# A change to a kernel

A Trainium2 kernel in raw Bass. Each change is traced through the code before it is run; then its result is given, and at the end why.

## The inputs

From the reference program:

~~~python
D_MODEL = 1024
BATCH = 1
SEQ = 256
DEPTH = 2
DEC_BATCH = 8
DEC_SEQ = 8
PAST_LEN = 2048
PAGE_SIZE = 128
MIX_W = D_MODEL
GROUP_W = MIX_W // 4
HEAD_DIM = 64
N_HEADS = GROUP_W // HEAD_DIM
RWKV_DECAY_RANK = 32
RWKV_ICL_RANK = 32
RWKV_GATE_RANK = 64
RWKV_GN_EPS = 64e-5
RWKV_COLS = 3 * GROUP_W + RWKV_DECAY_RANK + RWKV_ICL_RANK + RWKV_GATE_RANK
CONV_K = 4
RG_BLOCKS = N_HEADS
RG_BLOCK_W = GROUP_W // RG_BLOCKS
RG_C = 8.0
RG_COLS = 2 * GROUP_W
GDN_COLS = 4 * GROUP_W + 2 * N_HEADS
GLA_DK = HEAD_DIM // 2
GLA_GATE_RANK = 16
GLA_TAU = 16.0
GLA_COLS = 2 * N_HEADS * GLA_DK + 2 * GROUP_W + GLA_GATE_RANK
IN_COLS = RWKV_COLS + RG_COLS + GDN_COLS + GLA_COLS
D_FF = ((8 * D_MODEL // 3 + 127) // 128) * 128
CHUNK = 64
NORM_EPS = 1e-6
IN_SPLITS = [RWKV_COLS, RWKV_COLS + RG_COLS, RWKV_COLS + RG_COLS + GDN_COLS]
GDN_SPLITS = [3 * GROUP_W, 4 * GROUP_W, 4 * GROUP_W + N_HEADS]
kernel_name = 'hybrid_rwkv7_rglru_gdn_gla_macaron_step'
F32 = jnp.float32
~~~

The reference program's inputs, by name, type and shape:

~~~text
x_prompt: float32 [1, 256, 1024]
x_sample: float32 [8, 8, 1024]
state_rwkv_shift: float32 [2, 8, 896]
state_rwkv_wkv: float32 [2, 8, 4, 64, 64]
state_rglru_conv: float32 [2, 8, 3, 256]
state_rglru_h: float32 [2, 8, 256]
state_gdn_conv: float32 [2, 8, 3, 768]
state_gdn_S: float32 [2, 8, 4, 64, 64]
state_gla_S: float32 [2, 8, 4, 32, 64]
norm_ffn1: float32 [2, 1024]
ffn1_gate: float32 [2, 1024, 2816]
ffn1_up: float32 [2, 1024, 2816]
ffn1_down: float32 [2, 2816, 1024]
norm_mix: float32 [2, 1024]
w_in: float32 [2, 1024, 3224]
w_out: float32 [2, 1024, 1024]
rwkv_mu: float32 [2, 896]
rwkv_w0: float32 [2, 256]
rwkv_w2: float32 [2, 32, 256]
rwkv_a0: float32 [2, 256]
rwkv_a2: float32 [2, 32, 256]
rwkv_g2: float32 [2, 64, 256]
rwkv_k_k: float32 [2, 256]
rwkv_k_a: float32 [2, 256]
rwkv_r_k: float32 [2, 4, 64]
rwkv_ln_w: float32 [2, 256]
rwkv_ln_b: float32 [2, 256]
rg_conv_w: float32 [2, 4, 256]
rg_conv_b: float32 [2, 256]
rg_wa: float32 [2, 4, 64, 64]
rg_ba: float32 [2, 256]
rg_wx: float32 [2, 4, 64, 64]
rg_bx: float32 [2, 256]
rg_lambda: float32 [2, 256]
gdn_conv_w: float32 [2, 4, 768]
gdn_A_log: float32 [2, 4]
gdn_dt_bias: float32 [2, 4]
gdn_norm_w: float32 [2, 64]
gla_g2: float32 [2, 16, 128]
gla_gb: float32 [2, 128]
gla_norm_w: float32 [2, 64]
norm_ffn2: float32 [2, 1024]
ffn2_gate: float32 [2, 1024, 2816]
ffn2_up: float32 [2, 1024, 2816]
ffn2_down: float32 [2, 2816, 1024]
norm_final: float32 [1024]
~~~

## The kernel

This version passes the check below. Parts that the changes do not touch are left out, as marked.

~~~python
from contextlib import ExitStack
import numpy as np
import concourse.bass as bass
from concourse import mybir
F32, F32R, U32 = mybir.dt.float32, mybir.dt.float32r, mybir.dt.uint32
ACT = mybir.ActivationFunctionType
ALU = mybir.AluOpType
D, DEPTH, SEQ, DECB, DECT = 1024, 2, 256, 8, 8
TOK = SEQ + DECB * DECT
GW, HD, NH, DK = 256, 64, 4, 32
CH = 64
NC = TOK // CH
DEC = NC - 1
FF = 2816
KT, FT = D // 128, FF // 128
# ... lines 16 to 20 left out
RING = 4
FFN_UNITS = 3 * FT
IN_TILES = 26
IN0 = FFN_UNITS
# ... lines 25 to 31 stand in the diff
T_RW, T_GDN, T_SMALL, T_Z, T_GLA, T_GT, T_RG, T_RGG = 0, 7, 13, 14, 16, 20, 22, 24
TILE_COL = ([128 * i for i in range(7)] + [GDN0 + 128 * i for i in range(6)] + [None]
            + [GDN0 + 3 * GW + 128 * i for i in range(2)] + [GLA0 + 128 * i for i in range(6)]
            + [RG0 + 128 * i for i in range(4)])
def columns(spec):
    at, out = 0, {}
# ... lines 38 to 41 left out
PAR, PARN = columns([
    ("n1", 8), ("nm", 8), ("n2", 8), ("mu", 7), ("w0", 2), ("a0", 2), ("kk", 2), ("ka", 2), ("rk", 2),
# ... lines 44 to 46 left out
CST, CSTN = columns([
    ("hones", 128), ("ones", 128), ("tri", 256),
    ("lev", 7 * 64), ("cmask", TOK), ("seqm", 8), ("e6", 1), ("e12", 1), ("gne", 1),
    ("one", 1), ("nf", 8)])
SIN, SINN = columns([("shift", 7 * 8), ("rgc", 2 * 8 * 3), ("h", 2 * 8), ("gc", 6 * 8 * 3)])
SOUT, SOUTN = columns([("shift", 7 * 9), ("rgc", 2 * 9 * 3), ("h", 2 * 9), ("gc", 6 * 9 * 3)])
MST, MSTN = columns([("rw", 2 * NSEQ * 64), ("gdn", 2 * NSEQ * 64), ("gla", NSEQ * 64)])
# ... lines 54 to 68 stand in the diff
    "R0_mm": 2, "R0T": 2, "rR_mm": 5, "gR_mm": 5, "rR": 5,
    "gR": 5, "rU_mm": 5, "gU_mm": 5, "rU": 5, "gU": 5, "rM_mm": 4, "gM_mm": 4, "rM": 8, "gM": 8, "out_mm": 3,
    "yo": 3, "yo_dec": 3, "ysq0": 1, "ysq1": 1, "ysq2": 1, "yrs": 2, "mean_mm": 1, "mean_read": 1, "var_mm": 3, "VM": 6, "dec_mm": 3,
    "dec_decay": 3, "dec_add": 3,
}
V_STEPS, A_STEPS, G_STEPS = 114, 34, 17
class Signal:
    def __init__(self, ctx, nc, name, n=1):
# ... lines 77 to 94 stand in the diff
            return ctx.enter_context(nc.sbuf_tensor(name, shape, dt))
        def signal(name, n=1):
            s = Signal(ctx, nc, name, n)
            signals.append(s)
            return s
        signals = []
        x = sb("x", [128, KT, TOK])
        xh = sb("xh", [128, KT, TOK], F32R)
        xl = sb("xl", [128, KT, TOK], F32R)
        raw = sb("raw", [128, RING, 1024])
        wh = sb("wh", [128, RING, 1024], F32R)
        wl = sb("wl", [128, RING, 1024], F32R)
        pr = sb("pr", [128, PARN])
# ... lines 108 to 115 left out
        with nc.sbuf_tensor("hid_h", [128, FT, TOK], F32R) as hid_h, \
                nc.sbuf_tensor("hid_l", [128, FT, TOK], F32R) as hid_l, \
# ... lines 118 to 120 left out
        ps = ctx.enter_context(nc.psum_tensor("ps", [128, 8, 512], F32))
# ... lines 122 to 124 left out
        def P(name, i=0, n=1):
            return pr[:, PAR[name][0] + i:PAR[name][0] + i + n]
        def C(name, i=0, n=None):
            at, w = CST[name]
            return cs[:, at + i:at + i + (w if n is None else n)]
        PT = "q (p t) -> q p t"
        CP = "q (c p t) -> q c p t"
# ... lines 132 to 136 left out
        gz, eG, kbe, qe = (A(u, 640, PT, p=2) for u in (24, 26, 28, 30))
        KQ = A(32, 1280, "q (c p k t) -> q c p k t", c=NC, p=2, k=2)
# ... lines 139 to 145 left out
        xm = A(60, 7 * TOK, PT, p=7)
        sg, cum, Pinv = (A(u, 640, PT, p=2) for u in (67, 69, 71))
        Pprev, kmod, bPi, kPi, bL, kL, kk = (A(u, 640, PT, p=2) for u in (26, 28, 30, 32, 34, 36, 38))
        ra, rsq, rtm = (A(u, 640, PT, p=2) for u in (52, 54, 56))
        gcp = A(73, 6 * CVP, PT, p=6)
        cq = A(52, 6 * TOK, PT, p=6)
        gsq = A(64, 4 * TOK, PT, p=4)
        Gb, Gd, kd, vb = (A(u, 640, PT, p=2) for u in (62, 78, 74, 76))
        E = A(64, 640, CP, c=NC, p=2)
        EM = A(66, 1280, "q (c p k t) -> q c p k t", c=NC, p=2, k=2)
        kq = A(70, 1280, "q (c p k t) -> q c p k t", c=NC, p=2, k=2)
        Gc = tiny[:, 0:10].rearrange("q (c p) -> q c p", c=NC)
# ... lines 158 to 161 left out
        lB, lE, lkd, ltm = (A(u, 320) for u in (78, 61, 66, 67))
        lqs, lks = [A(62, 320), A(63, 320)], [A(64, 320), A(65, 320)]
# ... lines 164 to 176 left out
        nsq = A(49, 8 * TOK, PT, p=8)
# ... lines 178 to 187 left out
        tri = C("tri").rearrange("q (d k t) -> q d k t", d=2, k=2)
        lev = C("lev").rearrange("q (l t) -> q l t", l=7)
        sel = P("glag", 0, 256).rearrange("q (p m) -> q p m", p=2)
        wrg = [P("wa", 0, 128).rearrange("q (p m) -> q p m", p=2), P("wx", 0, 128).rearrange("q (p m) -> q p m", p=2)]
        half = [slice(0, 64), slice(64, 128)]
        I64 = [lev[half[b], 0, :] for b in range(2)]
        def seqs(v, pad, first=0, n=DECT):
            at = (pad + SEQ) if pad else SEQ
            flat = v[..., at:at + DECB * (DECT + pad)]
            if len(v.shape) == 2:
                return flat.rearrange("q (s t) -> q s t", s=DECB)[:, :, first:first + n]
            return flat.rearrange("q p (s t) -> q p s t", s=DECB)[:, :, :, first:first + n]
        def chunked(v):
            return v.rearrange("q p (c t) -> q c p t", c=NC)
        def splits(layer, first, count, split, eng):
            with eng.Fori(0, count // RING) as i:
                for k in range(RING):
# ... lines 205 to 210 stand in the diff
                ps[:, bank:8, :].rearrange("q b t -> q (b t)")
            return flat[:, lo * w:hi * w].rearrange("q (u t) -> q u t", u=hi - lo)
        DEC_BANK = (6, 4, 3)
# ... lines 214 to 220 stand in the diff
        v_step, a_step, g_step = signal("v_step", V_STEPS), signal("a_step", A_STEPS), signal("g_step", G_STEPS)
        sq_ready, xh_ready, xl_ready, x_new = (signal(n, 24) for n in ("sq_ready", "xh_ready", "xl_ready", "x_new"))
        sum_mm, rstd_ready = signal("sum_mm", 3), signal("rstd_ready", 3)
# ... lines 224 to 230 stand in the diff
            eng.wait_ge(s.sem, value).then_inc(passed.sem, 1)
        def plain(eng, s, value):
            eng.wait_ge(s.sem, value)
# ... lines 234 to 282 stand in the diff
                return pe.matmul(out, b, rh, start=False, stop=stop)
            def wsl(s, k):
                return wh[:, s, k * 128:(k + 1) * 128], wl[:, s, k * 128:(k + 1) * 128]
# ... lines 286 to 307 stand in the diff
            def ffn(layer, f):
                base = f * FFN2
# ... lines 310 to 316 stand in the diff
                        gate_up(i, m)
                on(pe, layer, hl_ready, f * FT + FT - 3)
                on(pe, layer, gu_read, f * FT + FT - 1)
                def down(k, i=0, start=False, stop=False):
                    n = base + 2 * FT + k
                    pe.wait_ge(lo_ready.sem, layer * UNITS + i * RING + n + 1)
                    at = bass.ds(i * RING + k, 1)
                    rh = hid_h[:, at, :].rearrange("q a t -> q (a t)")
                    rl = hid_l[:, at, :].rearrange("q a t -> q (a t)")
# ... lines 326 to 332 stand in the diff
                with pe.Fori(0, (FT - 2) // RING) as i:
                    for k in range(1, 1 + RING):
                        down(k, i)
                down(FT - 1, stop=True)
# ... lines 337 to 344 left out
            def lora(layer):
                on(pe, layer, "lora_in")
                lo = P("lora", 0, 256)
                for rows, bank in ((slice(0, 32), 2), (slice(32, 64), 4), (slice(64, 128), 6)):
                    for p in range(2):
                        ins = pe.matmul(ps[:, bank + p, 0:TOK], lo[rows, p * 128:p * 128 + 128], xm[rows, 6, :], start=True, stop=True)
                    put(ins, "lora_mm")
            def rw_sums(layer):
                on(pe, layer, "sg")
                on(pe, layer, "kk_sq")
# ... lines 355 to 383 left out
            def rw_rows(layer):
# ... lines 385 to 415 left out
            def gdn_rows(layer):
# ... lines 417 to 577 left out
            def head_squares(layer, g):
                on(pe, layer, f"ysq{g}")
                on(pe, layer, "yo_dec", g + 1)
                for p in range(2):
                    ins = pe.matmul(ps[:, 2 * g + p, 0:TOK], C("hones"), ysq[g][:, p, :], start=True, stop=True)
                put(ins, "var_mm")
            def dec_states(layer, g):
# ... lines 585 to 590 left out
                for p in range(2):
                    for b in range(2):
# ... lines 593 to 601 left out
                            ins = pe.matmul(o, gkdt[half[b], DEC, p, :], um, start=True, stop=True)
                        else:
# ... lines 604 to 611 stand in the diff
                    on(pe, layer, in_read, m - 1 if m >= RING + 2 else m - 3)
                    tile_mm(layer, IN0 + m, m % 2)
# ... lines 614 to 624 left out
                gdn_rows(layer)
# ... lines 626 to 661 left out
                for m in range(KT):
                    if m in DEC_BANK:
                        on(pe, layer, "dec_add", DEC_BANK.index(m) + 1)
                    tile_mm(layer, OUT0 + m, m)
                ffn(layer, 1)
            for k in range(KT):
                pe.wait_ge(sq_ready.sem, DEPTH * 24 + k + 1)
                ins = pe.matmul(ps[:, 7, 0:TOK], C("ones"), nsq[:, k, :], start=(k == 0), stop=(k == KT - 1))
            ins.then_inc(sum_mm.sem, 1)
        @block.scalar
        def _(act):
# ... lines 673 to 683 stand in the diff
                act.wait_ge(sum_mm.sem, layer * 3 + which + 1)
                st(act.activation(lnt[:], ps[:, 7, 0:TOK], ACT.Ln, bias=C("e6"), scale=1.0 / D))
                st.settle()
                act.activation(rstd[:], lnt[:], ACT.Exp, scale=-0.5).then_inc(rstd_ready.sem, 1)
            def ffn(layer, f):
                base = f * FFN2
                def gate(m, i):
                    t = layer * 2 * FT + f * FT + i * 2 + m
                    split_hi(layer, base + RING + 2 * m, i)
                    act.wait_ge(gs_ready.sem, t + 1)
                    act.activation(gus[:, m, :], gus[:, m, :], ACT.Silu).then_inc(sil_ready.sem, 1)
                    split_hi(layer, base + RING + 2 * m + 1, i)
                    act.wait_ge(act_ready.sem, t + 1)
                    at = bass.ds(i * 2 + m, 1)
                    act.activation(hid_h[:, at, :].rearrange("q a t -> q (a t)"), gus[:, m, :], ACT.Copy).then_inc(hh_ready.sem, 1)
# ... lines 699 to 718 stand in the diff
                norm_split(layer, 1, "nm")
                rms(layer, 1)
                for m in range(9):
                    split_hi(layer, IN0 + RING + m)
                on(act, layer, "xm")
                st(act.activation(xm[0:32, 6, :], xm[0:32, 6, :], ACT.Tanh))
                say(act.activation(xm[64:128, 6, :], xm[64:128, 6, :], ACT.Sigmoid), "lora_in")
                for m in range(9, 13):
                    split_hi(layer, IN0 + RING + m)
                on(act, layer, "lora_mm", 1)
                for p in range(2):
                    say(act.activation(sg[:, p, :], ps[:, 2 + p, 0:TOK], ACT.Sigmoid, bias=P("w0", p)), "sg")
                on(act, layer, "lora_mm", 2)
                on(act, layer, "shift_kept")
                for p in range(2):
                    say(act.activation(ra[:, p, :], ps[:, 4 + p, 0:TOK], ACT.Sigmoid, bias=P("a0", p)), "ra")
                on(act, layer, "lora_mm", 3)
                for p in range(2):
                    say(act.activation(rw_g[:, p, :], ps[:, 6 + p, 0:TOK], ACT.Copy), "rw_gc")
                for m in range(13, 17):
                    split_hi(layer, IN0 + RING + m)
# ... lines 740 to 873 left out
                st(act.activation(ysq[0][:], ps[:, 0:2, 0:TOK], ACT.Ln, bias=C("gne"), scale=1.0 / HD))
                on(act, layer, "var_mm", 3)
                st(act.activation(ysq_12[:], ps[:, 2:6, 0:TOK], ACT.Ln, bias=C("e6"), scale=1.0 / HD))
                st.settle()
                say(act.activation(ysq[0][:], ysq[0][:], ACT.Exp, scale=-0.5), "yrs")
                say(act.activation(ysq_12[:], ysq_12[:], ACT.Exp, scale=-0.5), "yrs")
                for g, k0 in ((0, 0), (1, 4), (2, 6)):
                    on(act, layer, "o_ready", g + 2)
                    say(act.activation(xh[:, k0:k0 + 2, :], yo[g][:], ACT.Copy), "o_hi")
                for m in range(26, 26 + KT):
                    split_hi(layer, IN0 + RING + m)
                for name in ("shift_kept", "gc_kept", "rgc_kept", "rg_kept"):
                    on(act, layer, name)
                act.dma_start(sout[bass.ds(layer, 1), :, :].rearrange("a q n -> (a q) n"), so[:]).then_inc(state_out.sem, 16)
                on(act, layer, "dec_add")
                for name in ("rM", "gM", "lS"):
                    on(act, layer, name)
# ... lines 891 to 901 stand in the diff
            act.wait_ge(a_step.sem, DEPTH * A_STEPS + 1)
            act.activation(rstd[:], lnt[:], ACT.Exp, scale=-0.5).then_inc(rstd_ready.sem, 1)
            act.wait_ge(state_out.sem, DEPTH * 32)
        @block.vector
        def _(ve):
# ... lines 907 to 925 stand in the diff
                apart(ve, rstd_ready, rstd_ready.upto(layer, 2 * f + 1))
                def gate(m, i):
                    t = layer * 2 * FT + f * FT + i * 2 + m
                    ve.wait_ge(unit_used.sem, layer * UNITS + i * RING + base + 2 * m + 2)
                    tt(gus[:, m, :], ps[:, 2 * m, 0:TOK], rstd[:], ALU.mult).then_inc(gs_ready.sem, 1)
                    tt(gus[:, 2 + m, :], ps[:, 2 * m + 1, 0:TOK], rstd[:], ALU.mult).then_inc(gu_read.sem, 1)
                    split_lo(layer, base + RING + 2 * m, i)
# ... lines 933 to 935 left out
                    split_lo(layer, base + RING + 2 * m + 1, i)
                    ve.wait_ge(hh_ready.sem, t + 1)
                    at = bass.ds(i * 2 + m, 1)
                    tt(hid_l[:, at, :].rearrange("q a t -> q (a t)"), gus[:, m, :],
                       hid_h[:, at, :].rearrange("q a t -> q (a t)").bitcast(F32), ALU.subtract).then_inc(hl_ready.sem, 1)
# ... lines 941 to 949 stand in the diff
                def evac(m):
                    ve.wait_ge(unit_used.sem, layer * UNITS + IN0 + m + 1)
                    src = ps[:, m if m < RING else m % 2, 0:TOK]
                    padded = {T_RW: (rwp, 1), T_GDN: (gcp, 3), T_RG: (rgp, 3)}
                    for t0, n in ((T_RW, 7), (T_GDN, 6), (T_RG, 2)):
                        if t0 <= m < t0 + n:
                            buf, pad = padded[t0]
                            st(tt(buf[:, m - t0, pad:pad + SEQ], src[:, 0:SEQ], rstd[:, 0:SEQ], ALU.mult))
                            st(tt(seqs(buf[:, m - t0, :], pad, pad), src[:, SEQ:].rearrange("q (s t) -> q s t", s=DECB),
                                  rstd[:, SEQ:].rearrange("q (s t) -> q s t", s=DECB), ALU.mult), in_read)
                            break
                    else:
                        dst = small if m == T_SMALL else gz[:, m - T_Z, :] if T_Z <= m < T_GLA else \
                            gla[:, m - T_GLA, :] if m < T_GT else gt[:, m - T_GT, :] if m < T_RG else rgg[:, m - T_RGG, :]
                        st(tt(dst, src, rstd[:], ALU.mult), in_read)
                    split_lo(layer, IN0 + RING + m)
                def rw_mix():
                    on(ve, layer, "pads")
                    st.settle()
                    st(tt(xm[:, :, 0:SEQ], rwp[:, :, 0:SEQ], rwp[:, :, 1:1 + SEQ], ALU.subtract))
                    st(tt(seqs(xm, 0), seqs(rwp, 1, 0), seqs(rwp, 1, 1), ALU.subtract))
# ... lines 971 to 1015 left out
                def conv(dst, src, tiles, w, name, bias=None, these=None):
# ... lines 1017 to 1053 left out
                def gdn_keys():
# ... lines 1055 to 1065 left out
                    say(ve.tensor_copy(Gc, ps[:, 4, 0:10].rearrange("q (c p) -> q c p", c=NC)), "Gc")
# ... lines 1067 to 1125 left out
                def gla_chain():
# ... lines 1127 to 1129 left out
                    for c in range(DEC):
                        dst = chain_l[:, c + 1, :] if c + 1 < DEC else Mgla[:, 0, :]
# ... lines 1132 to 1147 left out
                def rg_scan():
# ... lines 1149 to 1161 left out
                    first = seqs(rgb, 0, 0, 1).rearrange("q p s t -> q p (s t)")
                    st(tt(first, first, rgt[:, :, 0:DECB], ALU.add))
# ... lines 1164 to 1166 left out
                    for p in range(2):
                        say(ve.tensor_tensor_scan(ri[:, p, :], rga[:, p, :], rgb[:, p, :], 0.0, ALU.mult, ALU.add), "rg_h")
                    st.settle()
                    on(ve, layer, "gates")
                    say(tt(rr[:], ri[:], rgg[:], ALU.mult), "o_ready")
                def o_low(k, src, g):
                    on(ve, layer, "o_hi", g)
                    say(tt(xl[:, k:k + 2, :], src, xh[:, k:k + 2, :].bitcast(F32), ALU.subtract), "o_lo")
# ... lines 1175 to 1177 left out
                        f"XY{g}")
                def inverse(g, l):
# ... lines 1180 to 1185 stand in the diff
                        on(ve, layer, f"inv_mm{g}", 2 * l)
                        say(tt(y_, y_, banks(2 * g, (0, blocks(l))), ALU.subtract), f"XY{g}")
                    if l < 5:
                        turn(g, blocks(l))
                def recurrences():
                    for c in range(NC):
                        on(ve, layer, "gR_mm", c + 1)
                        say(tt(RR[1][:, c], bvt[:, c], ps[:, 1, 0:128].rearrange("q (p t) -> q p t", p=2), ALU.subtract), "gR")
                        on(ve, layer, "gU_mm", c + 1)
# ... lines 1195 to 1198 left out
                        for g, (M, D_) in enumerate(((Mrw, rP), (Mgdn, eG))):
                            on(ve, layer, ("rM_mm", "gM_mm")[g], c + 1)
                            for p in range(2):
                                dst = chain_of[g][:, c + 1, p, :] if c + 1 < DEC else M[:, p, 0, :]
                                say(stt(dst, chain_of[g][:, c, p, :], D_[:, p, t:t + 1], ps[:, 6 + g, p * 64:p * 64 + 64], ALU.mult, ALU.add),
# ... lines 1204 to 1212 left out
                def finish(g):
# ... lines 1214 to 1217 left out
                    if g == 0:
                        for p in range(2):
                            st(ts(y[:, p, :], y[:, p, :], P("lnw", p), P("lnb", p), ALU.mult, ALU.add))
                        st.settle()
                        st(tt(y[:], y[:], rw_bonus[:], ALU.add))
                        st.settle()
                        say(tt(y[:], y[:], rw_g[:], ALU.mult), "o_ready")
                    else:
                        say(stt(y[:], y[:], P("gnw" if g == 1 else "glw"), (gz if g == 1 else gt)[:], ALU.mult, ALU.mult), "o_ready")
                def dec_add(g):
# ... lines 1228 to 1230 left out
                    if g < 2:
                        M = (Mrw, Mgdn)[g]
                        v = M[:, :, 1:, :].rearrange("q p s v -> q p (s v)")
                        say(tt(v, v, ps[:, b0:b0 + 2, :], ALU.add), "dec_add")
# ... lines 1235 to 1244 stand in the diff
                ve.wait_ge(unit_used.sem, layer * UNITS + IN0)
                work = {8: [rw_mix], 12: [rw_decay], 13: [rw_keys], 16: [rw_scaled], 20: [rw_masks],
# ... lines 1247 to 1255 left out
                gdn_keys()
# ... lines 1257 to 1299 left out
                for m in range(IN_TILES, IN_TILES + KT):
                    split_lo(layer, IN0 + RING + m)
# ... lines 1302 to 1315 stand in the diff
                def kept(buf, pad, name, dims):
                    n = pad
# ... lines 1318 to 1321 left out
                apart(gp, state_in, layer * 32 + 32)
                for buf, pad, name, dims in ((rwp, 1, "shift", 7), (gcp, 3, "gc", 6), (rgp, 3, "rgc", 2)):
                    st(gp.memset(buf[:, :, 0:pad], 0.0))
                    src = si[:, SIN[name][0]:SIN[name][0] + SIN[name][1]].rearrange("q (k s t) -> q k s t", k=dims, s=DECB)
                    ins = gp.tensor_copy(seqs(buf, pad, 0, pad), src)
                    say(ins, "pads") if dims == 2 else st(ins)
                say(gp.memset(chain[:], 0.0), "chain_zero")
                on(gp, layer, in_read, 7)
                say(kept(rwp, 1, "shift", 7), "shift_kept")
                on(gp, layer, "kkraw")
                on(gp, layer, "xm")
                say(gp.tensor_tensor(rsq[:], kk[:], kk[:], ALU.mult), "kk_sq")
                on(gp, layer, "rb")
                on(gp, layer, "rw_P")
                say(gp.tensor_tensor(bPi[:], ra[:], Pinv[:], ALU.mult), "bPi")
# ... lines 1337 to 1367 left out
                say(gp.tensor_copy(kq[:, :, :, 1, :], chunked(cq[:, 0:2, :])), "kq_q")
# ... lines 1369 to 1374 left out
                        say(gp.tensor_tensor(EM[:].rearrange("q c p k t -> q (c p) k t")[:, lo:lo + n, j, :], e_, m_, ALU.mult), "EM")
# ... lines 1376 to 1400 left out
                for g in range(3):
# ... lines 1402 to 1411 left out
                    for j, (dst, src) in enumerate(srcs):
                        for p in range(2):
                            ins = gp.tensor_tensor(dst[:, p], src[:, DEC, p, :].unsqueeze(1).broadcast_to([128, DECB, 64]), sm, ALU.mult)
                            say(ins, "VM") if j == len(srcs) - 1 else st(ins)
                    on(gp, layer, "out_mm", g + 1)
                    if g < 2:
                        for p in range(2):
                            v = (Mrw, Mgdn)[g][:, p, 1:, :]
                            d_ = seqs((rP, eG)[g][:, p, :], 0)[:, :, DECT - 1:DECT].broadcast_to([128, DECB, 64])
                            ins = gp.tensor_tensor(v, v, d_, ALU.mult)
                            say(ins, "dec_decay") if p else st(ins)
                    else:
                        v = Mgla[:, 1:, :]
# ... lines 1425 to 1432 stand in the diff
    shapes = {"xT": [128, KT, TOK], "wts": [DEPTH * UNITS, 128, 1024], "par": [DEPTH, 128, PARN], "cst": [128, CSTN],
              "sin": [DEPTH, 128, SINN], "mst": [DEPTH, 128, MSTN]}
    args = [nc.dram_tensor(n, shapes[n], F32, kind="ExternalInput").ap() for n in INS]
    args += [nc.dram_tensor(n, s, F32, kind="ExternalOutput").ap() for n, s in OUTS.items()]
    program(nc, *args)
def constants(norm_final):
    c = np.zeros((128, CSTN), np.float32)
    def put(name, a):
        at, n = CST[name]
# ... lines 1442 to 1445 left out
    put("ones", np.ones((128, 128)))
# ... lines 1447 to 1459 left out
    at, n = CST["nf"]
    c[:, at:at + n] = norm_final.reshape(KT, 128).T
    return c
def tiles(a):
    return np.moveaxis(a.reshape(*a.shape[:-1], -1, 128), -1, -2)
def lay_out(i):
    i = {k: np.asarray(v) for k, v in i.items()}
    L = DEPTH
    x = np.concatenate([i["x_prompt"][0], i["x_sample"].reshape(-1, D)])
    xT = x.T.reshape(KT, 128, TOK).transpose(1, 0, 2)
    def cols(w):
        return w.reshape(KT, 128, -1, 128).transpose(2, 1, 0, 3).reshape(-1, 128, 1024)
    wts = []
# ... lines 1473 to 1478 left out
        for m, at in enumerate(TILE_COL):
# ... lines 1480 to 1482 left out
        for at, src, n in ((0, b0, NH), (32, b0 + NH, NH), (64, GLA_GD, 16)):
            tw[:, T_SMALL * 128 + at:T_SMALL * 128 + at + n] = w[:, src:src + n]
        wts += ffn(1) + [cols(tw), cols(i["w_out"][l])] + ffn(2)
    wts = np.concatenate(wts)
    par = np.zeros((L, 128, PARN), np.float32)
    def put(name, a):
        at, n = PAR[name]
# ... lines 1490 to 1504 left out
        at = PAR["glag"][0] + 64 * h
# ... lines 1506 to 1517 left out
        at, n = MST[name]
# ... lines 1519 to 1522 left out
    return dict(xT=xT, wts=wts, par=par, cst=constants(i["norm_final"]), sin=sin, mst=mst)
def take_back(r):
    y = r["yT"].transpose(1, 0, 2).reshape(D, TOK).T
    L = DEPTH
    so, mo = r["sout"], r["mout"]
    def small_of(name, k, n):
        at, w = SOUT[name]
# ... lines 1530 to 1532 left out
        at, w = MST[name]
# ... lines 1534 to 1548 left out
~~~

## The check

Each version is built for the chip and then run in the instruction-level simulator with its race detector on. The run must end, and the outputs must be finite and agree with the reference within bounds. A version can fail by a data race, a semaphore race, a deadlock, NaN or inf, wrong values, a read of memory that it has not written, or a refusal by the build. The simulator fills memory that was never written with NaN and refuses most reads of bytes that still belong to an earlier tile.

## Change 1, to the kernel above

~~~diff
--- before.py
+++ after.py
@@ -25,7 +25,7 @@
 OUT0 = IN0 + IN_TILES
 FFN2 = OUT0 + KT
 UNITS = FFN2 + FFN_UNITS
-assert FFN2 % RING == 0 and (2 * FT) % RING == 0
+assert (2 * FT) % RING == 0
 RW_COLS, RG_COLS, GDN_COLS = 3 * GW + 128, 2 * GW, 4 * GW + 2 * NH
 RG0, GDN0, GLA0 = RW_COLS, RW_COLS + RG_COLS, RW_COLS + RG_COLS + GDN_COLS
 GLA_GD = GLA0 + 2 * NH * DK + 2 * GW
@@ -54,15 +54,14 @@
 RWP = 1 + SEQ + DECB * (1 + DECT)
 CVP = 3 + SEQ + DECB * (3 + DECT)
 MIX_SIGNALS = {
-    "pads": 1, "chain_zero": 1, "xm": 7, "lora_in": 1, "lora_mm": 3, "sg": 2, "ra": 2,
-    "rw_gc": 2, "shift_kept": 1, "kkraw": 2, "kk_sq": 1, "rkr": 2, "kk_sum": 1, "rk_sum": 1, "cum": 2, "prev": 1,
+    "padded": ("pads", "chain_zero"), "xm": 7, "lora_in": 1, "lora_mm": 3, "sg": 2, "ra": 2,
+    "rw_gc": 2, "shift_kept": 1, "kkraw": 2, "kk_sq": 1, "rkr": 2, "head_sums": ("kk_sum", "rk_sum", "gdn_sum"), "cum": 2, "prev": 1,
     "rw_P": 1, "kk_rn": 1, "rb": 1, "rw_ops": 1, "kPi": 1, "bPi": 1, "bonus": 1, "kbL": 4,
     "rw_pairs": 2, "rw_pairs_read": 6,
-    "rw_rows_mm": 3, "rw_rows": 1, "conv": 6, "cq": 1,
-    "gates": 1, "beta": 1, "gsq": 1, "sp_dt": 1, "gdn_sum": 1, "gdn_rn": 1, "gcum": 1, "Gb_mm": 1, "Gb": 2,
-    "eG": 1, "bb_mm": 1, "Gc_mm": 1, "Gc": 1, "gq": 1, "kq": 1, "kq_q": 1, "vb": 1, "Gdiff": 1, "E": 1, "Glast": 1,
-    "eGd": 1, "kd": 1, "EM": 4, "KQ_mm": 1, "KQ": 3, "gdn_rows_mm": 2, "gdn_rows": 1, "gc_kept": 1,
-    "gla_z": 1, "gla_ab": 1, "gla_q": 1, "gla_min": 1, "gla_ln": 1, "At_zero": 1, "lD": 6, "lE": 6, "lqs": 6,
+    "rw_rows_mm": 3, "rw_rows": 1, "conv": 6, "gdn_act": ("cq", "gsq", "beta", "sp_dt", "gdn_rn"),
+    "gates": 1, "gcum": 1, "gdn_spread": ("Gb_mm", "bb_mm", "Gc_mm"), "Gb": 2, "eG": 1,
+    "gdn_keys": ("gq", "kq", "vb", "Gc", "Gdiff", "Glast", "kd"), "kq_q": 1, "E": 1, "eGd": 1, "EM": 4, "KQ_mm": 1, "KQ": 3, "gdn_rows_mm": 2, "gdn_rows": 1, "gc_kept": 1,
+    "gla_z": 1, "gla_log": ("gla_ab", "gla_ln"), "gla_in": ("gla_q", "gla_min"), "At_zero": 1, "lD": 6, "lE": 6, "lqs": 6,
     "lks": 6, "gla_lev": 7, "gla_take": 14, "lBl": 1, "leB": 1, "lkd": 1, "gla_rows_mm": 2, "gla_rows": 1,
     "xc": 2, "rg_mm": 2, "rg_gates": 4, "sp_lam": 1, "rg_y": 2, "rg_a": 1, "rg_b2": 1, "rg_b": 1, "rg_h": 2,
     "rg_kept": 1, "rgc_kept": 1, "lS_mm": 1, "lS": 4, "o_ready": 4, "o_hi": 4, "o_lo": 4, "LB0": 6, "LB1": 6, "inv_mm0": 10, "inv_mm1": 10, "XY0": 11, "XY1": 11, "T0": 5, "T1": 5,
@@ -77,18 +76,27 @@
         self.sem, self.n, self.given, self.name = ctx.enter_context(nc.semaphore(name)), n, 0, name
     def upto(self, layer, k=None):
         return layer * self.n + (self.n if k is None else k)
+    def one_more(self):
+        self.given += 1
+        return self, self.given
+class Stage:
+    def __init__(self, whole, at):
+        self.sem, self.whole, self.at = whole.sem, whole, at
+    def upto(self, layer, k=None):
+        return self.whole.upto(layer, self.at)
+    def one_more(self):
+        assert self.whole.given % self.whole.n + 1 == self.at, (self.whole.name, self.at)
+        return self.whole.one_more()
 class Steps:
     def __init__(self, eng, own, layer, wait):
         self.eng, self.own, self.layer, self.last, self.wait = eng, own, layer, None, wait
     def __call__(self, ins, sig=None):
         sig = sig or self.own
         ins.then_inc(sig.sem, 1)
-        sig.given += 1
-        self.last = (sig, sig.given)
+        self.last = sig.one_more()
         return ins
     def settle(self):
-        sig, k = self.last
-        self.wait(self.eng, sig, sig.upto(self.layer, k))
+        self.wait(self.eng, *self.last)
 def program(nc, xT, wts, par, cst, sin, mst, yT, sout, mout):
     with ExitStack() as ctx:
         def sb(name, shape, dt=F32):
@@ -205,6 +213,8 @@
                     split(layer, first + k, i)
             for k in range(count // RING * RING, count):
                 split(layer, first + k)
+        def slot(layer, n):
+            return (layer * UNITS + n) % RING
         def banks(bank, runs, w=64):
             lo, hi = runs
             flat = ps[:, bank:bank + 3, :].rearrange("q b t -> q (b t)") if bank <= 5 else \
@@ -214,7 +224,9 @@
         def blocks(level):
             return 10 if level <= 2 else 8
         raw_in = [signal(f"raw_in{s}") for s in range(RING)]
+        x_in = [signal(f"x_in{s}") for s in range(4)]
         const_in, y_out = signal("const_in"), signal("y_out")
+        norms_in = signal("norms_in")
         par_in, state_in, state_out = (signal(n) for n in ("par_in", "state_in", "state_out"))
         hi_ready, lo_ready = signal("hi_ready", UNITS), signal("lo_ready", UNITS)
         unit_used = signal("unit_used", UNITS)
@@ -224,7 +236,13 @@
         gs_ready, gu_read, sil_ready, act_ready, hh_ready, hl_ready = (
             signal(n, 2 * FT) for n in ("gs_ready", "gu_read", "sil_ready", "act_ready", "hh_ready", "hl_ready"))
         in_read = signal("in_read", IN_TILES)
-        S = {name: signal(name, n) for name, n in MIX_SIGNALS.items()}
+        S = {}
+        for name, n in MIX_SIGNALS.items():
+            if isinstance(n, tuple):
+                whole = signal(name, len(n))
+                S.update({part: Stage(whole, k + 1) for k, part in enumerate(n)})
+            else:
+                S[name] = signal(name, n)
         passed = signal("passed")
         OWN_WAITS = (mybir.EngineType.PE, mybir.EngineType.Pool)
         def apart(eng, s, value):
@@ -234,49 +252,53 @@
         def on(eng, layer, s, k=None):
             s = S[s] if isinstance(s, str) else s
             apart(eng, s, s.upto(layer, k)) if eng.engine in OWN_WAITS else eng.wait_ge(s.sem, s.upto(layer, k))
-        def per_slot(s):
-            return len(range(s, UNITS, RING))
         def raw_landed(eng, layer, n, i):
-            s = n % RING
-            eng.wait_ge(raw_in[s].sem, (layer * per_slot(s) + i + n // RING + 1) * 16)
+            eng.wait_ge(raw_in[slot(layer, n)].sem, ((layer * UNITS + n) // RING + i + 1) * 16)
         def slot_free(eng, layer, n, i):
-            if n >= RING:
+            if layer * UNITS + n >= RING:
                 eng.wait_ge(unit_used.sem, layer * UNITS + i * RING + n - RING + 1)
         block = ctx.enter_context(nc.Block())
         @block.sync
         def _(sp):
+            def load(unit, i=0):
+                s = unit % RING
+                sp.dma_start(raw[:, s, :], wts[bass.ds(i * RING + unit, 1), :, :].rearrange("n p c -> (n p) c")) \
+                    .then_inc(raw_in[s].sem, 16)
+            def load_x(s):
+                sp.dma_start(x[:, 2 * s:2 * s + 2, :], xT[:, 2 * s:2 * s + 2, :]).then_inc(x_in[s].sem, 16)
+            def stream(first, end):
+                with sp.Fori(0, (end - first) // RING) as i:
+                    for u in range(first, first + RING):
+                        sp.wait_ge(lo_ready.sem, i * RING + u - RING + 1)
+                        load(u, i)
+                for u in range(first + (end - first) // RING * RING, end):
+                    sp.wait_ge(lo_ready.sem, u - RING + 1)
+                    load(u)
+            load(0)
+            load_x(0)
+            load(1)
+            for s in range(1, 4):
+                load_x(s)
+            load(2)
+            load(3)
             sp.dma_start(cs[:], cst).then_inc(const_in.sem, 16)
-            sp.dma_start(x[:], xT).then_inc(const_in.sem, 16)
-            def load(layer, n, i=0):
-                s = n % RING
-                unit = layer * UNITS + i * RING + n
-                sp.dma_start(raw[:, s, :], wts[bass.ds(unit, 1), :, :].rearrange("n p c -> (n p) c")) \
-                    .then_inc(raw_in[s].sem, 16)
-            with sp.Fori(0, DEPTH) as layer:
-                for n in range(RING):
-                    load(layer, n)
-                held = (OUT0 + RING) // RING - 1
-                assert (OUT0 + RING) % RING == 0
-                for lo, hi in ((0, held), (held, UNITS // RING - 1)):
-                    if lo:
-                        apart(sp, S["rU_mm"], S["rU_mm"].upto(layer))
-                        apart(sp, S["gU_mm"], S["gU_mm"].upto(layer))
-                    with sp.Fori(lo, hi) as i:
-                        for n in range(RING, 2 * RING):
-                            sp.wait_ge(lo_ready.sem, layer * UNITS + i * RING + n - RING + 1)
-                            load(layer, n, i)
-                for n in range(UNITS // RING * RING, UNITS):
-                    sp.wait_ge(lo_ready.sem, layer * UNITS + n - RING + 1)
-                    load(layer, n)
-                apart(sp, lo_ready, layer * UNITS + UNITS)
-            sp.wait_ge(x_new.sem, DEPTH * 24 + KT)
-            sp.dma_start(yT, x[:]).then_inc(y_out.sem, 16)
-            sp.wait_ge(y_out.sem, 16)
+            done = RING
+            for layer in range(DEPTH):
+                held = layer * UNITS + OUT0 + RING
+                stream(done, held)
+                apart(sp, S["rU_mm"], S["rU_mm"].upto(layer))
+                apart(sp, S["gU_mm"], S["gU_mm"].upto(layer))
+                done = held
+            stream(done, DEPTH * UNITS)
+            for s in range(4):
+                sp.wait_ge(x_new.sem, DEPTH * 24 + 2 * s + 2)
+                sp.dma_start(yT[:, 2 * s:2 * s + 2, :], x[:, 2 * s:2 * s + 2, :]).then_inc(y_out.sem, 16)
+            sp.wait_ge(y_out.sem, 64)
         @block.tensor
         def _(pe):
             def put(ins, name):
                 ins.then_inc(S[name].sem, 1)
-                S[name].given += 1
+                S[name].one_more()
             def three(out, a, b, rh, rl, start, stop):
                 pe.matmul(out, a, rh, start=start, stop=False)
                 pe.matmul(out, a, rl, start=False, stop=False)
@@ -286,22 +308,22 @@
             def tile_mm(layer, n, bank, i=0):
                 pe.wait_ge(lo_ready.sem, layer * UNITS + i * RING + n + 1)
                 for k in range(KT):
-                    ins = three(ps[:, bank, 0:TOK], *wsl(n % RING, k), xh[:, k, :], xl[:, k, :], k == 0, k == KT - 1)
+                    ins = three(ps[:, bank, 0:TOK], *wsl(slot(layer, n), k), xh[:, k, :], xl[:, k, :], k == 0, k == KT - 1)
                 ins.then_inc(unit_used.sem, 1)
             def norm_sums(layer, which):
                 for k in range(KT):
                     pe.wait_ge(sq_ready.sem, layer * 24 + which * KT + k + 1)
                     ins = pe.matmul(ps[:, 7, 0:TOK], C("ones"), nsq[:, k, :], start=(k == 0), stop=(k == KT - 1))
                 ins.then_inc(sum_mm.sem, 1)
-            def first_tiles(layer, base, which):
+            def first_tiles(layer, base, which, tiles=range(RING), sums=True):
                 for k in range(KT):
-                    if k == KT - 2:
+                    if k == KT - 2 and sums:
                         norm_sums(layer, which)
                     pe.wait_ge(xl_ready.sem, layer * 24 + which * KT + k + 1)
-                    for m in range(RING):
+                    for m in tiles:
                         if k == 0:
                             pe.wait_ge(lo_ready.sem, layer * UNITS + base + m + 1)
-                        s = (base + m) % RING
+                        s = slot(layer, base + m)
                         ins = three(ps[:, m, 0:TOK], *wsl(s, k), xh[:, k, :], xl[:, k, :], k == 0, k == KT - 1)
                         if k == KT - 1:
                             ins.then_inc(unit_used.sem, 1)
@@ -310,7 +332,12 @@
                 def gate_up(i, m):
                     tile_mm(layer, base + 2 * m, 2 * m, i)
                     tile_mm(layer, base + 2 * m + 1, 2 * m + 1, i)
-                first_tiles(layer, base, 2 * f)
+                if layer == 0 and f == 0:
+                    first_tiles(layer, base, 0, range(0, 2), sums=False)
+                    pe.wait_ge(const_in.sem, 16)
+                    first_tiles(layer, base, 0, range(2, RING))
+                else:
+                    first_tiles(layer, base, 2 * f)
                 with pe.Fori(1, FT // 2) as i:
                     for m in range(2):
                         pe.wait_ge(gu_read.sem, layer * 2 * FT + f * FT + i * 2 + m - 1)
@@ -326,7 +353,7 @@
                     for m in (0, 1, 4, 5, 6, 7, 2, 3):
                         if start and m == 2:
                             on(pe, layer, gu_read, (f + 1) * FT)
-                        ins = three(ps[:, m, 0:TOK], *wsl(n % RING, m), rh, rl, start, stop)
+                        ins = three(ps[:, m, 0:TOK], *wsl(slot(layer, n), m), rh, rl, start, stop)
                     ins.then_inc(unit_used.sem, 1)
                 down(0, start=True)
                 on(pe, layer, hl_ready, (f + 1) * FT)
@@ -604,8 +631,7 @@
                             ins = pe.matmul(ps[r, b0, :], lkt[half[b], DEC, p, :], vm, start=True, stop=True)
                 put(ins, "dec_mm")
             after_tile = {11: [lora], 15: [rw_sums], 19: [rw_products], 22: [rw_rows]}
-            pe.wait_ge(const_in.sem, 32)
-            with pe.Fori(0, DEPTH) as layer:
+            for layer in range(DEPTH):
                 ffn(layer, 0)
                 first_tiles(layer, IN0, 1)
                 for m in range(RING, IN_TILES):
@@ -673,11 +699,22 @@
             def split_hi(layer, n, i=0):
                 raw_landed(act, layer, n, i)
                 slot_free(act, layer, n, i)
-                act.activation(wh[:, n % RING, :], raw[:, n % RING, :], ACT.Copy).then_inc(hi_ready.sem, 1)
+                s = slot(layer, n)
+                act.activation(wh[:, s, :], raw[:, s, :], ACT.Copy).then_inc(hi_ready.sem, 1)
+            def first_split():
+                for n in range(2):
+                    split_hi(0, n)
+                act.wait_ge(norms_in.sem, 16)
+                for k in range(KT):
+                    act.wait_ge(x_in[k // 2].sem, 16)
+                    act.activation(xh[:, k, :], x[:, k, :], ACT.Copy, scale=P("n1", k)).then_inc(xh_ready.sem, 1)
+                for n in range(2, RING):
+                    split_hi(0, n)
+                for k in range(KT):
+                    act.activation(nsq[:, k, :], x[:, k, :], ACT.Square).then_inc(sq_ready.sem, 1)
             def norm_split(layer, which, name):
                 for k in range(KT):
-                    if which:
-                        act.wait_ge(x_new.sem, layer * 24 + (which - 1) * KT + k + 1)
+                    act.wait_ge(x_new.sem, layer * 24 + (which - 1) * KT + k + 1)
                     act.activation(xh[:, k, :], x[:, k, :], ACT.Copy, scale=P(name, k)).then_inc(xh_ready.sem, 1)
                     act.activation(nsq[:, k, :], x[:, k, :], ACT.Square).then_inc(sq_ready.sem, 1)
             def rms(layer, which):
@@ -699,20 +736,25 @@
                 with act.Fori(0, FT // 2) as i:
                     for m in range(2):
                         gate(m, i)
-                splits(layer, base + 2 * FT + RING, min(FT, UNITS - RING - base - 2 * FT), split_hi, act)
-            with act.Fori(0, DEPTH) as layer:
+                splits(layer, base + 2 * FT + RING, min(FT, (DEPTH - layer) * UNITS - RING - base - 2 * FT), split_hi, act)
+            for layer in range(DEPTH):
                 st = Steps(act, a_step, layer, plain)
                 def say(ins, name):
                     return st(ins, S[name])
-                def fetch(dst, src, sem):
-                    act.dma_start(dst, src[bass.ds(layer, 1), :, :].rearrange("a q n -> (a q) n")).then_inc(sem.sem, 16)
-                fetch(pr[:], par, par_in)
-                for n in range(RING):
-                    split_hi(layer, n)
-                act.wait_ge(const_in.sem, 32)
+                def fetch(dst, src, sem, of=layer):
+                    act.dma_start(dst, src[bass.ds(of, 1), :, :].rearrange("a q n -> (a q) n")).then_inc(sem.sem, 16)
+                if layer == 0:
+                    act.dma_start(pr[:, 0:8], par[0, :, 0:8]).then_inc(norms_in.sem, 16)
+                    act.dma_start(pr[:, 8:], par[0, :, 8:]).then_inc(par_in.sem, 16)
+                    first_split()
+                    act.wait_ge(const_in.sem, 16)
+                else:
+                    act.wait_ge(par_in.sem, layer * 16 + 16)
+                    norm_split(layer, 0, "n1")
+                rms(layer, 0)
                 act.wait_ge(par_in.sem, layer * 16 + 16)
-                norm_split(layer, 0, "n1")
-                rms(layer, 0)
+                if layer:
+                    act.wait_ge(state_out.sem, layer * 32)
                 fetch(si[:], sin, state_in)
                 fetch(ms[:], mst, state_in)
                 ffn(layer, 0)
@@ -891,11 +933,12 @@
                 act.dma_start(mout[bass.ds(layer, 1), :, :].rearrange("a q n -> (a q) n"), ms[:]).then_inc(state_out.sem, 16)
                 norm_split(layer, 2, "n2")
                 rms(layer, 2)
+                on(act, layer, xl_ready)
+                if layer + 1 < DEPTH:
+                    fetch(pr[:], par, par_in, layer + 1)
                 ffn(layer, 1)
-                on(act, layer, x_new)
-                on(act, layer, xl_ready)
-                act.wait_ge(state_out.sem, layer * 32 + 32)
             for k in range(KT):
+                act.wait_ge(x_new.sem, DEPTH * 24 - KT + k + 1)
                 act.activation(nsq[:, k, :], x[:, k, :], ACT.Square).then_inc(sq_ready.sem, 1)
             act.wait_ge(sum_mm.sem, DEPTH * 3 + 1)
             act.activation(lnt[:], ps[:, 7, 0:TOK], ACT.Ln, bias=C("e6"), scale=1.0 / D).then_inc(a_step.sem, 1)
@@ -907,19 +950,19 @@
             tt, ts, stt = ve.tensor_tensor, ve.tensor_scalar, ve.scalar_tensor_tensor
             def split_lo(layer, n, i=0):
                 ve.wait_ge(hi_ready.sem, layer * UNITS + i * RING + n + 1)
-                s = n % RING
+                s = slot(layer, n)
                 tt(wl[:, s, :], raw[:, s, :], wh[:, s, :].bitcast(F32), ALU.subtract).then_inc(lo_ready.sem, 1)
             def norm_low(layer, which, name, scale=None):
                 def add(k):
                     stt(x[:, k, :], ps[:, k, 0:TOK], scale, x[:, k, :], ALU.mult, ALU.add).then_inc(x_new.sem, 1)
                 ahead = RING
-                if which:
+                if scale:
                     for k in range(ahead):
                         add(k)
                 for k in range(KT):
                     ve.wait_ge(xh_ready.sem, layer * 24 + which * KT + k + 1)
                     stt(xl[:, k, :], x[:, k, :], P(name, k), xh[:, k, :].bitcast(F32), ALU.mult, ALU.subtract).then_inc(xl_ready.sem, 1)
-                    if which and k + ahead < KT:
+                    if scale and k + ahead < KT:
                         add(k + ahead)
             def ffn(layer, f):
                 base = f * FFN2
@@ -941,9 +984,9 @@
                 with ve.Fori(0, FT // 2) as i:
                     for m in range(2):
                         gate(m, i)
-                splits(layer, base + 2 * FT + RING, min(FT, UNITS - RING - base - 2 * FT), split_lo, ve)
+                splits(layer, base + 2 * FT + RING, min(FT, (DEPTH - layer) * UNITS - RING - base - 2 * FT), split_lo, ve)
                 ve.wait_ge(unit_used.sem, layer * UNITS + base + FFN_UNITS)
-            with ve.Fori(0, DEPTH) as layer:
+            for layer in range(DEPTH):
                 st = Steps(ve, v_step, layer, plain)
                 def say(ins, name):
                     return st(ins, S[name])
@@ -1180,6 +1223,7 @@
                     y_ = Y[g][:, 0:blocks(l), :]
                     if l == 0:
                         on(ve, layer, f"LB{g}", 1)
+                        ve.wait_ge(lo_ready.sem, layer * UNITS + OUT0 + RING)
                         eye = lev[:, 0, :].unsqueeze(1).broadcast_to([128, 10, CH])
                         say(tt(y_, eye, LB[g][:], ALU.subtract), f"XY{g}")
                     else:
@@ -1235,10 +1279,15 @@
                     else:
                         v = Mgla[:, 1:, :].rearrange("q s v -> q (s v)")
                         say(tt(v, v, ps[:, b0, :], ALU.add), "dec_add")
-                for n in range(RING):
-                    split_lo(layer, n)
-                ve.wait_ge(const_in.sem, 32)
-                norm_low(layer, 0, "n1")
+                if layer == 0:
+                    for n in range(2):
+                        split_lo(layer, n)
+                    norm_low(layer, 0, "n1")
+                    for n in range(2, RING):
+                        split_lo(layer, n)
+                    ve.wait_ge(const_in.sem, 16)
+                else:
+                    norm_low(layer, 0, "n1", 0.5)
                 ffn(layer, 0)
                 norm_low(layer, 1, "nm", 0.5)
                 on(ve, layer, rstd_ready, 2)
@@ -1302,14 +1351,14 @@
                 ve.wait_ge(unit_used.sem, layer * UNITS + FFN2)
                 norm_low(layer, 2, "n2", 1.0)
                 ffn(layer, 1)
-                for k in range(KT):
-                    stt(x[:, k, :], ps[:, k, 0:TOK], 0.5, x[:, k, :], ALU.mult, ALU.add).then_inc(x_new.sem, 1)
+            for k in range(KT):
+                stt(x[:, k, :], ps[:, k, 0:TOK], 0.5, x[:, k, :], ALU.mult, ALU.add).then_inc(x_new.sem, 1)
             ve.wait_ge(rstd_ready.sem, DEPTH * 3 + 1)
             for k in range(KT):
                 stt(x[:, k, :], x[:, k, :], C("nf", k, 1), rstd[:], ALU.mult, ALU.mult).then_inc(x_new.sem, 1)
         @block.gpsimd
         def _(gp):
-            with gp.Fori(0, DEPTH) as layer:
+            for layer in range(DEPTH):
                 st = Steps(gp, g_step, layer, apart)
                 def say(ins, name):
                     return st(ins, S[name])
@@ -1425,8 +1474,8 @@
                         d_ = seqs(lB, 0)[:, :, DECT - 1:DECT].broadcast_to([128, DECB, 64])
                         say(gp.tensor_tensor(v, v, d_, ALU.mult), "dec_decay")
                 apart(gp, state_out, layer * 32 + 32)
-        for s in [v_step, a_step, g_step, in_read] + list(S.values()):
-            assert s.given == s.n, (s.name, s.given)
+        for s in [v_step, a_step, g_step, in_read] + [s.whole if isinstance(s, Stage) else s for s in S.values()]:
+            assert s.given == s.n * DEPTH, (s.name, s.given)
 INS = ("xT", "wts", "par", "cst", "sin", "mst")
 OUTS = {"yT": [128, KT, TOK], "sout": [DEPTH, 128, SOUTN], "mout": [DEPTH, 128, MSTN]}
 def declare(nc):
~~~

### Trace

1. Hunks in diff order.
   - The assert on FFN2 is dropped.
   - `MIX_SIGNALS` groups single-count names into tuples. `Stage` and `one_more` are new, and `settle` uses the cumulative count.
   - `slot(layer, n)` is new. So are the signals `x_in[0..3]` and `norms_in`.
   - `raw_landed` and `slot_free` use global unit numbers.
   - The SP stream is rewritten: x arrives in four pieces and yT leaves in four pieces.
   - PE: slots go through `slot`, and the first tiles of layer 0 run in two halves.
   - ACT: `first_split`, the `norm_split` wait, split counts that cross layers, and `pr` fetched ahead during `ffn(layer, 1)`.
   - VE: `norm_low` for layer 1 carries the adds of layer 0, and `inverse` gains a `lo_ready` wait.
   - GP: the layer loop is unrolled. The final assert becomes `s.n * DEPTH`.

2. Constants. FT=22, FFN_UNITS=66, IN0=66, OUT0=92, FFN2=100, UNITS=166. 166%4=2, so layer 1 starts in slot 2. The dropped FFN2 assert still holds (100%4=0), and nothing printed needs it now.

3. Do loader and readers agree on slots? SP puts unit U in U%4. Readers use `(layer * UNITS + n) % RING`. Unit 166 (layer 1, n=0) is slot 2. `raw_landed` asks (166//4+1)*16 = 42*16. Units 2, 6, ..., 166 are 42 loads. Inside a Fori both sides step by 4, so the slot is fixed and the count rises by one per trip. They agree.

4. Stream ranges. `stream(4, 96)` makes 23 trips, the last loading 92..95. `stream(96, 262)` makes 41 trips to 259, then 260 and 261. `stream(262, 332)` makes 17 trips to 329, then 330 and 331. Each load waits `lo_ready >= U-3`, the low split of unit U-4. VE's wait on `hi_ready` puts the ACT read before that too. The slot is free.

5. Split counts. Layer 0, f=1: `min(22, 332-4-100-44=184)` = 22, so n = 148..169, which includes units 166..169 for layer 1. Layer 1 omits its own first four splits on both ACT and VE. Layer 1, f=1: 166-4-144 = 18, n = 148..165. The total is 332. Could unit 169 deadlock? `slot_free` asks `unit_used >= 166`, met by `down(21)` of unit 165, whose `lo_ready` 166 comes earlier. No cycle.

6. Start-up. ACT splits units 0 and 1, waits `norms_in` 16, then writes xh[k] after `x_in[k//2]`. VE splits 0 and 1, then runs `norm_low` with scale None and so no adds; P("n1") and x reach it through `xh_ready`. It splits 2 and 3 afterwards. PE needs `lo_ready` 1 and 2 and `xl_ready` for the first pass. It then waits `const_in` 16 before C("ones"), and its second pass waits `lo_ready` 3 and 4. ACT's high splits 2 and 3 and its squares need nothing from PE. `unit_used` rises 0, 1, 2, 3 in order. No cycle. `PAR` begins with n1, width 8, which matches `pr[:, 0:8]` if `columns` starts at zero; its body is left out.

7. Is the rest of `pr` ordered in layer 0? ACT waits `par_in` 16 after `rms(0, 0)`, before any mix work and before nm. VE's nm use follows `xh_ready`. The GP start waits `state_in`, whose DMAs are issued after that `par_in` wait and after ACT's `const_in` wait. The printed PE users of `pr` follow ACT signals.

8. Prefetching `pr` for layer 1 during `ffn(0, 1)` is the suspicious overwrite. Who still reads the old `pr`? The last printed reader is `norm_low(0, 2, "n2")`. ACT waits `on(act, layer, xl_ready)` = 24 before the fetch. Each xl increment waited on `xh_ready`, so ACT's own n2 reads are complete too. lora, gates, lnw and glw readers end before the output tiles, which VE awaited through `unit_used` at FFN2. The printed FFN code uses no P. In layer 1, ACT waits `par_in` 32 before n1, and the others inherit it. Closed for printed readers.

9. `x_new` counts. Layer 0 yields 16 adds, then layer 1's `norm_low` adds eight more, to 24. ACT's `norm_split(1, 0)` waits 24-8+k+1 = 17..24. nm gives 25..32, n2 gives 33..40, the final adds 41..48. ACT's last squares wait 48-8+k+1. SP waits 48+2s+2 for x pieces 2s and 2s+1, and `y_out` reaches 64. All match.

10. PSUM at the layer boundary. VE's `ffn(0, 1)` ends on `unit_used >= 166`, so adds 0..3 read banks 0..3 after the matmuls. PE's layer 1 first tiles need `xl_ready` 25, which VE issues after those adds. Does bank 3's read finish first? The PSUM page of the Trainium skill gives VectorE a strict FIFO queue, so `xl_ready` 25, which comes from a later VE instruction than add(3), covers its read. Bank 7 is rewritten by `norm_sums`, which waits `sq_ready` of k=0; that alone does not cover add(7). However it sits at k == KT-2, after the `xl_ready` wait for k=5, and VE issues add(7) after xl(3), before xl(4). Closed.

11. nsq, xh and rstd in layer 1. The xh writes follow `x_new` 17, hence all layer 0 matmuls. nsq's earlier PE reads were covered by `sum_mm` in `rms(0, 2)`. The rstd rewrite follows those matmuls; VE's gate reads fed them.

12. State buffers. ACT waits `state_out` 32 before refetching si and ms. GP ends layer 0 on the same count, so so is not rewritten under its DMA. Unchanged in strength.

13. The new VE wait `lo_ready >= OUT0 + RING` = 96. Could VE wait for itself? Unit 95 is n=70+25, split in `evac(25)`. If `inverse` were called before that, VE would hang. The `work` table's remaining lines and the calls of `inverse` are left out. Nothing printed puts it early: `gdn_keys()` stands after the tile work, and PE's `after_tile` entries end with `rw_rows` at 22. SP holds units from 96 until `rU_mm` and `gU_mm`, and 95 is loaded before the hold. The target is reachable.

14. Stages. A grouped semaphore is safe when compute instructions of one engine increment it in tuple order. `one_more` asserts the order at build: pads then chain_zero fits the printed GP lines. The `head_sums`, `gdn_act` and `gdn_keys` increments are mostly left out. The printed one fits: Gc comes from VE in `gdn_keys`. A `Stage` wait asks layer*n+at, consistent with cumulative increments. `settle` with cumulative `given` equals the old layer*n+k. The final total n*DEPTH matches two traced bodies.

15. Weighing. No printed line shows a missing order or a wrong count. The riskiest new access is the `pr` overwrite in `ffn(0, 1)`, closed by `on(act, layer, xl_ready)`. The remaining doubt is the unseen stage order and the call place of `inverse`. The forecast is a pass.

Verdict before the run: it passes the check (chance of passing: 79 in 100).

### Result

The version failed with a data race.

~~~text
PsumBankConflict: PSUM bank conflict (core 0): PE WRITE(ps) and the earlier DVE READ(ps) both use PSUM bank 7, partitions 0-31, and nothing orders them: the earlier instruction is DVE instruction #1350 and engine PE is only synchronized with DVE instructions through #1343.
Prior Instruction I-9540 : DVE TensorScalarPtr out=[dt.float32@x_set+2240:[[2560, 128], [1, 320]]] in=[dt.float32@ps_set+3584:[[4096, 128], [1, 320]], 0.5, dt.float32@x_set+2240:[[2560, 128], [1, 320]]] op0=AluOpType.mult reverse0=False op1=AluOpType.add reverse1=False apply_transpose=False is_tensor_scalar_addr=False is_scalar_tensor_tensor=True is_tensor_tensor_scan=False negate_second_output=False  update:S[x_new]++1
Current Instruction I-6569 :  PE Matmult wait:S[sq_ready]>=49 out=[dt.float32@ps_set+3584:[[4096, 128], [1, 320]]] in=[dt.float32@ar_set+15680:[[25600, 128], [1, 320]], dt.float32@cs_set+128:[[1300, 128], [1, 128]]] start_tensor_calc=True stop_tensor_calc=False tile_size=(128, 128) tile_position=(0, 0) 
Prior Instruction Traceback:
  File 
~~~

## Trying a fix

The `sq_ready` wait for 49 is `DEPTH * 24 + k + 1` at k = 0, so the current instruction is PE's first final-sum matmul into bank 7. The prior one is VE's final add(7): it reads `ps[:, 7, 0:TOK]` (offset 3584 = 7 * 512). The eight final adds are consecutive, so #1350 is add(7) and #1343 is add(0). The change replaced ACT's `on(act, layer, x_new)`, a wait for all 48, by `x_new >= DEPTH * 24 - KT + k + 1`, which is 41 for k = 0. The first square thus vouches only for add(0), while PE overwrites bank 7. PE has to wait for `x_new` 48 before its first final sum. Placed on PE, the wait leaves ACT's squares piecewise. At the layer boundary `norm_sums` already follows add(7) through `xl_ready`.

~~~diff
--- before.py
+++ after.py
@@ -691,4 +691,5 @@
                     tile_mm(layer, OUT0 + m, m)
                 ffn(layer, 1)
+            pe.wait_ge(x_new.sem, DEPTH * 24)
             for k in range(KT):
                 pe.wait_ge(sq_ready.sem, DEPTH * 24 + k + 1)
~~~

The count is 16 + 24 + 8 = 48 increments of `x_new` through add(7), all from VE, so the wait puts every final PSUM read before PE's write. Increments 49 to 56 follow `rstd_ready`, which needs these matmuls, so they come after the wait and cannot race it. The adds need only `unit_used`, so no cycle arises. The fault lay at the program's end; a hidden fault in the output tail is the remaining risk. Chance of passing: 90 in 100.

The patched version passed the check.

The run confirms that waiting for `x_new` 48 on PE orders bank 7's last read before its new write and brings no deadlock; the patched version was not run on a chip. This cures the fault and keeps ACT's squares piecewise. It gives up overlap of PE's final sums with VE's adds. Summing into bank 0, with ACT's last `Ln` reading it there, would also do by the code, since `x_new` 41 follows add(0); that was not run.

## Why change 1 failed

A semaphore count vouches only for what came before it: the first square proves one add done, not the read of the bank that PE is about to write. The PSUM page of the Trainium skill states that a TensorE write and a VectorE read of one bank and quadrant at the same time are not arbitrated. On a chip an overlap would raise a collision error, and the read mostly returns wrong data; an early `start=True` write could also destroy the values add(7) needs (not run). Before the change, `on(act, layer, x_new)` after `ffn(layer, 1)` held every square back until all eight adds were done.

The trace in hindsight. Step 9 stopped short. It set "ACT's last squares wait 48-8+k+1" beside the increments and closed with "All match". The counts do match, and x[k] is ready for its square, but nothing asked what PE overwrites once the first square is out. Step 10 asked exactly that for the boundary between layers, and its answer there holds, but it never visited the final sum, which has no xl wait between the last adds and its first write. Step 1 recorded no removed wait, although the diff deletes `on(act, layer, x_new)`. Step 15's "No printed line shows a missing order" is therefore false. The recounted slots, stream trips and split counts in steps 3 to 5 stand, and the patched version leaves them alone.

To carry over. When a change replaces one wait for all increments by a wait per item, check every later read or write that relied on the full count, PSUM bank reuse by another engine included, and check it at the end of the kernel as well as between layers.
